# A change to a kernel

A Trainium2 kernel in raw Bass. Each change is traced through the code before it is run; then its result is given, and at the end why.

## The inputs

From the reference program:

~~~python
D_MODEL = 1024
BATCH = 1
SEQ = 512
DEPTH = 2
EPS = 1e-6
ROPE_THETA = 500000.0
Q_BLOCK = 128
D_FF = 2816
NEG_BIG = -1e30
FORCE_SCORE = 1e9
A_HEADS = 6
A_Q_RANK = 192
A_KV_RANK = 128
A_NOPE = 64
A_ROPE = 32
A_V = 64
B_HEADS = 6
B_KV_GROUPS = 2
B_HPG = B_HEADS // B_KV_GROUPS
B_DH = 64
B_ROT = B_DH // 4
CMP_LEN = 32
CMP_STRIDE = 16
SLC_LEN = 64
SLC_TOPN = 16
WINDOW = 512
C_HEADS = 4
C_DH = 32
C_ROT = C_DH // 4
MIX_WIDTH = A_HEADS * A_V + B_HEADS * B_DH + C_HEADS * 2 * C_DH
A_COLS = A_Q_RANK + A_KV_RANK + A_ROPE
B_COLS = B_HEADS * B_DH + 6 * B_KV_GROUPS * B_DH + 3 * B_HEADS
C_COLS = 3 * C_HEADS * 2 * C_DH
IN_COLS = A_COLS + B_COLS + C_COLS
DEPTH_2 = 1
D_MIX = D_MODEL
ATTN_HEAD_DIM = 64
ATTN_HEADS = (D_MIX // 2) // ATTN_HEAD_DIM
ATTN_WIDTH = ATTN_HEADS * ATTN_HEAD_DIM
DILATED_PATTERNS = ((128, 1), (512, 4), (2048, 16))
ALIBI_MAX_BIAS = 8.0
HGRN_KEY_DIM = 128
HGRN_VAL_DIM = 128
HGRN_HEADS = (D_MIX - ATTN_WIDTH) // HGRN_VAL_DIM
def setup_inputs(seed=0):
    out = dict(first_inputs(seed))
    for name, value in second_inputs(seed + 1).items():
        if name != "x":
            out[name + "_2"] = value
    return out
def setup_inputs(seed=0):
    import zlib
    import numpy as np
    out = dict(_drawn_inputs(seed))
    spreads = {}
    factors = {'ffn1_norm': 3.199,
     'mla_q_norm': 8.0,
     'mla_kv_norm': 5.676,
     'nsa_pe_k': 7.491,
     'diff_lk2': 2.71,
     'diff_sub_norm': 3.958,
     'ffn2_norm': 3.801,
     'norm1_w_2': 3.356,
     'attn_q_norm_w_2': 7.552,
     'attn_k_norm_w_2': 8.0,
     'hgrn_lb_fwd_2': 7.317,
     'hgrn_lb_bwd_2': 8.0,
     'hgrn_out_norm_w_2': 5.171,
     'norm2_w_2': 4.223}
    for name, (base, spread) in spreads.items():
        noise = np.random.default_rng([zlib.crc32(name.encode()), seed]).standard_normal(out[name].shape)
        drawn = base * np.exp(spread * noise) if base else spread * noise
        out[name] = jnp.asarray(drawn.astype(out[name].dtype))
    for name, factor in factors.items():
        out[name] = (out[name] * factor).astype(out[name].dtype)
    return out
~~~

## The kernel

This version passes the check below. Parts that the changes do not touch are left out, as marked.

~~~python
import math
import numpy as np
import concourse.bass as bass
from concourse import mybir
F32 = mybir.dt.float32
F32R = mybir.dt.float32r
BF16 = mybir.dt.bfloat16
I32 = mybir.dt.int32
ALU = mybir.AluOpType
ACT = mybir.ActivationFunctionType
AX = mybir.AxisListType
P = 128
D = 1024
T = 512
LAYERS = 2
KC = D // P
NT = T // P
D_FF = 2816
FFN_PAIRS = D_FF // P // 2
# ... lines 20 to 104 left out
    mult = np.zeros(dist.shape)
# ... lines 106 to 142 left out
def program(nc, ffn_w, mix_w, second_w, moe_w, x_in, pos_in, cols_in, rows_in, const_in, const2_in, out):
# ... lines 144 to 165 left out
    rms = sb("rms", T)
# ... lines 167 to 175 left out
    bank = [banks[:, b] for b in range(8)]
# ... lines 177 to 193 left out
    gate_scaled, silu_ready, hidden_ready = new("gate_scaled", "silu_ready", "hidden_ready")
    xg_ready, t14_ready, t_pool, step_pool = new("xg_ready", "t14_ready", "t_pool", "step_pool")
# ... lines 196 to 199 left out
    down_ready, down_used = new("down_ready", "down_used")
# ... lines 201 to 305 left out
    two_halves = lambda v: v.rearrange("p (a n) -> p a n", a=2)
# ... lines 307 to 311 left out
    in_turn = lambda w, sums: [w[0], sums[0], w[1], sums[1], sums[2], w[2], w[3]]
# ... lines 313 to 315 left out
    opens = lambda G: G % FFN_PAIRS == 0
    operand = lambda G, i: RAW[G % 2][FIRST[i]] if opens(G) else OPERAND[G % 2][i]
# ... lines 318 to 320 left out
    operand_lo = lambda G, i: RAW_LO[G % 2][FIRST[i]] if opens(G) else SECOND_LO_PART[G % 2] if second(G) and i == 0 else OPERAND_LO[G % 2][i]
    opened = lambda G: G // FFN_PAIRS + (not opens(G))
# ... lines 323 to 329 left out
    UPPER_HI, LOWER_HI = two_halves(upper_hi), two_halves(lower_hi)
    UPPER_LO, LOWER_LO = (two_halves(rounded(name, "mix", at, n))[:, :, 0:D] for name, at, n in (("upper_lo", 2048, 8192), ("lower_lo", 1024, 4096)))
# ... lines 332 to 335 left out
    UPPER, LOWER = two_halves(mix[:, 4096:6144]), two_halves(mix[:, 16384:18432])
# ... lines 337 to 339 left out
    V1 = [two_halves(ffn_more[:, T * n:T * n + T]) for n in range(2)]
    V15, C22 = two_halves(ffn_more[:, 1024:1536]), two_halves(ffn_more[:, 1536:2048])
    GATES = [ffn_more[:, 2048:2560], ffn_more[:, 2560:3072]]
    V16 = two_halves(GATES[1])
# ... lines 344 to 357 left out
    def x_ready(e, F, k):
        if F == 0:
            e.wait_ge(chunk_in[k], 16)
        elif F == 2:
            e.wait_ge(down_used, KC * FFN_PAIRS * F - KC + k + 1)
# ... lines 363 to 389 left out
    YS_LO = [rounded("outputs_low0", "const", C_BLK, T), rounded("outputs_low1", "rms", 0, T)]
# ... lines 391 to 518 left out
    def mla_groups(l):
        a = COL_MLAQ + 2 * l
        return [dict(src=[(CQ[:, 0], sq[:, 0]), (CQ[0:64, 1], sq[0:64, 1])], gain=[col(a), col(a + 1, slice(0, 64))], rms=QUERY_RMS, width=A_QR),
                dict(src=[(CKV[:, 0], MORE)], gain=[col(COL_MLAKV + l)], rms=MORE, width=128)]
# ... lines 523 to 531 left out
        cut = lambda t, X: t[X.start_partition():X.start_partition() + X.shape[0], :]
# ... lines 533 to 574 left out
    def _(sp):
# ... lines 576 to 583 left out
        def load_pair(G):
# ... lines 585 to 589 left out
            if opens(G):
# ... lines 591 to 594 left out
            if not opens(G):
# ... lines 596 to 695 left out
        for q in range(KC):
            sp.wait_ge(down_used, FFNS * FFN_PAIRS * KC + (PAIRS_OF_EXPERTS - 1) * KC + q + 1)
# ... lines 698 to 700 left out
    def _(pool):
# ... lines 702 to 704 left out
        def mixer_inputs(b):
            pieces_ = [j["piece"] for j in mixer_jobs(b) if j["piece"]]
            turns, done = turned_pairs(), c.at.get(rope_done.name, 0)
            def low(*list_):
                for n in list_:
                    q = pieces_[n]
                    pool.wait_ge(piece_high, c.next(piece_high))
                    pool.wait_ge(cos_done, c.made(cos_done))
                    pool.tensor_tensor(q["lo"], q["raw"], q["hi"].bitcast(F32), ALU.subtract).then_inc(piece_split, 1)
# ... lines 714 to 720 left out
            low(0, 1)
            low(2, 3, 4, 5, 6)
# ... lines 723 to 725 left out
            low(7)
# ... lines 727 to 732 left out
            low(8)
            cosine(2, 3, 4, 5, 6, 7)
            low(9)
            cosine(8, 9)
            low(10)
            cosine(10, 11)
            low(11, 12)
            cosine(12)
            low(13, 14)
            cosine(13)
            low(15)
            cosine(14)
            low(16)
            cosine(15)
            low(17)
# ... lines 748 to 762 left out
        def t3_difference(F):
            pool.wait_ge(xg_ready, 8 * F + 8)
            pool.wait_ge(t14_ready, 2 * F + 1)
            pool.tensor_tensor(T3, B22, B12, ALU.subtract).then_inc(t_pool, 1)
        def t2_difference(F):
            pool.wait_ge(x_low, lows_before(F) + 9)
            pool.tensor_tensor(T2, B22, T1, ALU.subtract).then_inc(t_pool, 1)
        def low_t3(F):
            pool.wait_ge(x_high, highs_before(F) + 10)
            pool.tensor_tensor(X_LO[5], T3, X_HI[5].bitcast(F32), ALU.subtract).then_inc(t_pool, 1)
        def low_t4(F):
            pool.wait_ge(x_high, highs_before(F) + 12)
            pool.tensor_tensor(X_LO[6], T4, X_HI[6].bitcast(F32), ALU.subtract).then_inc(t_pool, 1)
        def low(G, *list_):
            for i in list_:
                pool.wait_ge(w_high, turn(G, i) + 1)
                if not opens(G) and i < 3 and not (second(G) and i == 0):
                    pool.wait_ge(sum_ready, corners(G) + (4 if i == 2 else 3))
                if not opens(G) and i == 4:
                    pool.wait_ge(sum_ready, corners(G) + 4)
                pool.tensor_tensor(operand_lo(G, i), operand(G, i), operand_hi(G, i).bitcast(F32), ALU.subtract).then_inc(w_split, 1)
        def down_low(G, half):
            pool.wait_ge(d_high, 2 * G + half + 1)
            pool.tensor_tensor(W_DOWN_LO[half], STAGE[half], W_DOWN_HI[half].bitcast(F32), ALU.subtract).then_inc(down_split, 1)
        def corner_sums(G):
            pool.wait_ge(corner_copied, corners(G) + 4)
            pool.tensor_tensor(V15, V15, V1[G % 2], ALU.add).then_inc(corner_sum, 1)
        def step(ins):
            ins.then_inc(step_pool, c.one(step_pool))
            pool.wait_ge(step_pool, c.made(step_pool))
        def rope_angle(n):
            ang, rnd = SIN[n], SIN[2] if n < 2 else posf
            step(pool.tensor_scalar(ang, posf, cst(C_INV + n), 1.0, ALU.mult, ALU.mult))
            step(pool.tensor_scalar(rnd, ang, 1 / (2 * math.pi), ROUND, ALU.mult, ALU.add))
            step(pool.tensor_scalar(rnd, rnd, -ROUND, 1.0, ALU.add, ALU.mult))
        def rope_reduce(n, part):
            ang, tmp, rnd = SIN[n], COS[n], SIN[2] if n < 2 else posf
            step(pool.tensor_scalar(tmp, rnd, TWO_PI[part], 1.0, ALU.mult, ALU.mult))
            step(pool.tensor_tensor(ang, ang, tmp, ALU.subtract))
        def rope_ends(n):
            ang, tmp, rnd = SIN[n], COS[n], SIN[2] if n < 2 else posf
            step(pool.tensor_scalar(tmp, ang, math.pi / 2, 1.0, ALU.add, ALU.mult))
            step(pool.tensor_scalar(rnd, tmp, math.pi, -2 * math.pi, ALU.is_gt, ALU.mult))
            step(pool.tensor_tensor(tmp, tmp, rnd, ALU.add))
            pool.tensor_scalar(ang, ang, SIN_MAX, -SIN_MAX, ALU.min, ALU.max).then_inc(for_act, 1)
            pool.tensor_scalar(tmp, tmp, SIN_MAX, -SIN_MAX, ALU.min, ALU.max).then_inc(for_act, 1)
        def ffn(F):
            for j in range(FFN_PAIRS):
# ... lines 811 to 819 stand in the diff
                if j == 1:
                    down_low(G - 1, 1)
                corner_sums(G)
                if j == 1:
                    low_t3(F)
                low(G, 5)
                if j == 1:
                    low_t4(F)
                low(G, 6)
                if G not in LAST_OF_RUN:
                    low(G + 1, 0)
                down_low(G, 0)
                if G not in LAST_OF_RUN:
                    low(G + 1, 1, 2)
                down_low(G, 1)
# ... lines 835 to 847 stand in the diff
            for n in range(3, KC):
                out_low(lows[n])
            low(G, 0, 1, 2, 3)
        for l in range(LAYERS):
            b, F = l * per_layer, 2 * l
            if l == 0:
                low(0, 0, 1, 2, 3)
            else:
                low(FFN_PAIRS * F, 3)
            ffn(F)
            mixer_inputs(b)
            meet(pool, c, "pool")
            attention(mixer_pairs(), [j["piece"] for j in mixed_out(b + OUT_ITEM)])
            mixed(b + OUT_ITEM, F + 1)
            ffn(F + 1)
        pool.dma_start(table[:, 0:N_CONST2], const2_in).then_inc(second_in, 16)
        for n, q in enumerate([j["piece"] for j in second_jobs(base_second) if j["piece"]]):
            pool.wait_ge(piece_high, c.next(piece_high))
            pool.tensor_tensor(q["lo"], q["raw"], q["hi"].bitcast(F32), ALU.subtract).then_inc(piece_split, 1)
        pool.wait_ge(second_in, 16)
        meet(pool, c, "pool")
        attention(dilated_pairs())
        def total_less_cum(m):
            if m:
                pool.wait_ge(diag_mm, m)
            pool.wait_ge(log_ready, 2 * m + 2)
            pool.tensor_tensor(KSUM, pair(Z[0][:, m], NT), pair(Z[1][:, m], NT), ALU.add).then_inc(keys_ready, 1)
            for d in range(2):
                pool.wait_ge(scan_ready, c.next(scan_ready))
                pool.wait_ge(decay_ready, c.next(decay_ready, 0))
                pool.tensor_tensor(pair(DD[d][:, 0], NT), BC[d][:, :, P:P + 1].to_broadcast([P, NT, P]),
                                   cum(d), ALU.subtract).then_inc(diff_ready, 1)
        total_less_cum(0)
# ... lines 881 to 900 left out
    def _(act):
# ... lines 902 to 908 left out
        def high(G, *list_):
            for i in list_:
                n = turn(G, i)
                if opens(G):
                    raw_landed(act, G, FIRST[i])
                elif i in (0, 2, 6):
                    raw_landed(act, G)
                else:
                    act.wait_ge(sum_ready, corners(G) + (None, 1, None, 4, 3, 2)[i])
                if n >= 4:
                    act.wait_ge(strassen, 2 * n - 6)
                act.activation(operand_hi(G, i), operand(G, i), ACT.Copy).then_inc(w_high, 1)
# ... lines 921 to 934 left out
        def x_root(then=None):
            load_table(ACT.Sqrt)
            act.wait_ge(mean_ready, c.next(mean_ready))
            act.activation(rms, rms, ACT.Sqrt).then_inc(root_ready, 1)
            if then is not None:
                load_table(then)
        def x_parts(F, *list_):
            for k in list_:
                x_ready(act, F, k)
                v = slice(HALF * (k % 4), HALF * (k % 4) + HALF)
                act.activation((UPPER_HI if k < 4 else LOWER_HI)[:, :, v], two_halves(x[:, k]), ACT.Copy,
                               scale=col((COL_FFN1, COL_FFN2)[F % 2] + 8 * (F // 2) + k)).then_inc(x_high, 1)
        def x_gain(F, *list_):
            for k in list_:
                kk = HALF * (k % 4)
                act.activation((UPPER if k < 4 else LOWER)[:, :, kk:kk + HALF], two_halves(x[:, k]), ACT.Copy,
# ... lines 951 to 968 left out
        def high_t3(F):
            act.wait_ge(t_pool, 4 * F + 1)
            act.activation(X_HI[5], T3, ACT.Copy).then_inc(x_high, 1)
        def high_t2(F):
            act.wait_ge(t_pool, 4 * F + 2)
# ... lines 974 to 981 left out
        def corner(G, part, a):
            act.wait_ge(strassen, 2 * turn(G, part) + a + 1)
            if part == 0:
                act.activation(V1[G % 2][:, a], bank[a][:, 0:HALF], ACT.Copy).then_inc(corner_copied, 1)
            else:
                act.activation(V15[:, a], bank[a][:, HALF:T], ACT.Copy).then_inc(corner_copied, 1)
        def silu(G, f):
            act.wait_ge(gate_scaled, 2 * G + f + 1)
            act.activation(GATES[f], GATES[f], ACT.Silu).then_inc(silu_ready, 1)
        def mixed(b, F):
            lows, G = [j["piece"] for j in mixed_out(b)], FFN_PAIRS * F
            done = c.at.get(prod_ready.name, 0)
            def out_high(n):
                q = lows[n]
                if q["first"]:
                    arrived(q["item"])
                act.wait_ge(prod_ready, done + n - 2)
                act.activation(q["hi"], q["raw"], ACT.Copy).then_inc(piece_high, 1)
            for n in range(KC):
                if n + 3 < KC:
                    out_high(n + 3)
                if n == KC - 2:
                    high(G, 0)
                x_parts(F, n)
                if n == KC - 2:
                    high(G, 1)
                if n == KC - 1:
                    high(G, 2, 3)
                square(F, n)
                x_gain(F, n)
            c.skip(prod_ready, KC)
            c.skip(taken_dve, KC)
        def transposed(dst):
            for q in range(len(dst)):
                act.wait_ge(fold_ready, c.next(fold_ready))
                act.activation(dst[q], bank[4 + q % 2], ACT.Copy).then_inc(fold_copied, 1)
        def ffn(F):
            for j in range(FFN_PAIRS):
                G = FFN_PAIRS * F + j
                if j == 0:
# ... lines 1022 to 1041 stand in the diff
                high(G, 4)
                corner(G, 1, 0)
                corner(G, 1, 1)
                high(G, 5, 6)
                if G not in LAST_OF_RUN:
                    high(G + 1, 0)
                down_high(G, 0)
                if G not in LAST_OF_RUN:
                    high(G + 1, 1)
                silu(G, 0)
                if G not in LAST_OF_RUN:
                    high(G + 1, 2)
                if j == FFN_PAIRS - 1:
                    silu(G, 1)
                down_high(G, 1)
                if F == 0 and j == 4:
                    act.wait_ge(consts_in, 48)
                    act.activation(ident16, ident, ACT.Copy)
                    act.activation(tri16, cst(C_TRI, P), ACT.Copy)
                    act.activation(mask16[:, 2 * P:], cst(C_CMP, NT * N_CMP), ACT.Copy)
                if F == 0 and j == FFN_PAIRS - 1:
                    for m in range(3):
                        act.wait_ge(for_act, c.next(for_act))
                        act.activation(SIN[m], SIN[m], ACT.Sin, scale=cst(C_SIGN + m))
                        act.wait_ge(for_act, c.next(for_act))
                        last = act.activation(COS[m], COS[m], ACT.Sin)
                    last.then_inc(tables_ready, 1)
        def attention(pairs, PT, highs=(), behind=None):
            steps = NT * len(pairs)
            turns, sums = c.at.get(pT_ready.name, 0), c.at.get(pv_ready.name, 0)
            for a in range(steps + VALUES + 9):
                if highs and a in HIGHS_AT:
                    q = highs[HIGHS_AT.index(a)]
# ... lines 1075 to 1078 left out
                if 0 <= t < steps and pairs[t // NT]["bias"] is not None:
                    act.wait_ge(pT_ready, turns + 2 * t + 2)
                    act.wait_ge(pv_ready, max(sums + t - 2, 0))
# ... lines 1082 to 1094 left out
                if u:
                    act.wait_ge(pv_ready, sums + NT * (pairs.index(u) + 1))
# ... lines 1097 to 1104 left out
                if normed_pairs(pairs, a, 5):
                    act.wait_ge(o_mean, c.next(o_mean))
                    act.activation(rms, rms, ACT.Sqrt).then_inc(o_root, 1)
# ... lines 1108 to 1113 left out
        def mixer_inputs(l, b):
# ... lines 1115 to 1117 left out
            def high(*list_):
                for n in list_:
                    q = pieces_[n][1]
                    if q["first"]:
                        arrived(q["item"])
                    if n > 2:
                        act.wait_ge(prod_ready, done + pieces_[n - 3][0] + 1)
                    act.activation(q["hi"], q["raw"], ACT.Copy).then_inc(piece_high, 1)
# ... lines 1126 to 1136 left out
            high(0, 1, 2)
            for k in range(KC):
                x_part(k, COL_MIX + 8 * l, h_hi, down_used)
            for k in range(KC):
                x_square(k)
            high(3, 4)
            x_root()
            latents = queries["src"] + keys["src"]
            for n, (v, squares) in enumerate(latents):
                act.wait_ge(taken_dve, other + n + 1)
                act.activation(squares, v, ACT.Square).then_inc(mla_squared, 1)
                if n:
                    high(n + 4)
            for g in (queries, keys):
                act.wait_ge(mla_mean, c.next(mla_mean))
                act.activation(g["rms"], g["rms"], ACT.Sqrt).then_inc(mla_root, 1)
            high(7, 8)
# ... lines 1154 to 1156 left out
            high(9)
            take(*LATENT_JOBS[7:9])
            high(10)
            take(*LATENT_JOBS[9:11])
            high(11)
# ... lines 1162 to 1169 left out
            high(12, 13, 14)
            take_values(0)
            high(15, 16, 17)
# ... lines 1173 to 1177 left out
        def second_inputs(b):
# ... lines 1179 to 1181 left out
            sums, sums2 = c.at.get(x_summed.name, 0), c.at.get(x2_summed.name, 0)
            def high(n):
                q = pieces_[n][1]
                if q["first"]:
                    arrived(q["item"])
                if n == FEATURES:
                    act.wait_ge(head_sums, 8)
                elif n == FEATURES + 1:
                    act.wait_ge(prod_ready, done + FEATURES)
                elif n > FEATURES + 1:
                    act.wait_ge(prod_ready, done + pieces_[n - 1][0])
                elif 2 < n < FEATURES:
                    act.wait_ge(prod_ready, done + n - 2)
                act.activation(q["hi"], q["raw"], ACT.Copy).then_inc(piece_high, 1)
            def square(k):
                if k > 2:
                    act.wait_ge(x_summed, sums + max(k - 3, 1))
# ... lines 1199 to 1203 left out
            high(0)
            high(1)
            high(2)
            for k in range(KC):
                act.wait_ge(down_used, c.next(down_used))
# ... lines 1209 to 1211 left out
            high(3)
            high(4)
# ... lines 1214 to 1216 left out
            for n in range(FEATURES):
                if 1 < n < FEATURES - 3:
                    high(n + 3)
# ... lines 1220 to 1229 left out
                if n == 17:
                    high(FEATURES)
# ... lines 1232 to 1234 left out
            high(FEATURES + 1)
# ... lines 1236 to 1238 left out
            for n in range(FEATURES, len(jobs)):
                t, i = divmod(n - FEATURES, NT)
                if i == 0 and 0 < t < len(SECOND_TOKENS) - 1:
                    high(FEATURES + t + 1)
# ... lines 1243 to 1253 left out
        for l in range(LAYERS):
            b, F = l * per_layer, 2 * l
            if l == 0:
                for s in block_in:
                    c.skip(s, 16)
                high(0, 0)
                x_parts(0, 0, 1, 2, 3)
                high(0, 1)
                x_parts(0, 4, 5, 6, 7)
                high(0, 2, 3)
            else:
                high(FFN_PAIRS * F, 3)
# ... lines 1266 to 1268 left out
            c.skip(down_used, (FFN_PAIRS - 1) * KC)
# ... lines 1270 to 1274 left out
            c.skip(down_used, (FFN_PAIRS if l + 1 < LAYERS else FFN_PAIRS - 1) * KC)
# ... lines 1276 to 1306 left out
        def neighbours(m):
# ... lines 1308 to 1310 left out
            for d in range(2):
                act.activation(halves(LEVEL_KEYS[:, 0], 1)[d], halves(Z[d][:, m], 1)[d], ACT.Copy)
                act.activation(halves(rms, 1)[1 - d], halves(K2[d][:, m], 1)[1 - d], ACT.Exp).then_inc(decay_ready, 1)
# ... lines 1314 to 1320 left out
        def head_result(m):
            act.wait_ge(head_mm, m + 1)
            for i in range(NT):
                last = act.activation(rms[:, P * i:P * i + P], bank[7][:, P * i:P * i + P], ACT.Square,
# ... lines 1325 to 1434 left out
    def _(pe):
# ... lines 1436 to 1440 left out
        def first_pair(outs, parts, hi, lo, ready, sums=True):
            for k in range(KC):
                pe.wait_ge(x_high, c.next(x_high))
                for o, (w_hi, w_lo) in zip(outs, parts):
                    mm(o, w_hi(k), hi[:, k], start=k == 0, stop=False)
                    mm(o, w_lo(k), hi[:, k], start=False, stop=False)
            for n, (o, (w_hi, w_lo)) in enumerate(zip(outs, parts)):
# ... lines 1448 to 1452 left out
                if n == len(outs) - 1 and sums:
# ... lines 1454 to 1462 left out
        def mixer_inputs(l, b):
# ... lines 1464 to 1514 left out
            w = [ring[:, (b + CMP_ITEM + part) % SLOTS, :] for part in range(2)]
            for part in range(2):
                arrived(b + CMP_ITEM + part)
# ... lines 1518 to 1521 left out
            for i in range(CMP_LEN):
                for part in range(2):
                    for g in range(B_GROUPS):
                        s = slice(64 * g, 64 * g + 64)
                        last = mm(bank[6 + g][64 * part:64 * part + 64, 0:33], w[part][s, 64 * i:64 * i + 64],
                                  KB[s, part, i:i + CMP_STRIDE * 32 + 1:CMP_STRIDE], start=i == 0, stop=i == CMP_LEN - 1)
# ... lines 1528 to 1547 left out
        def mixed(b):
# ... lines 1549 to 1552 left out
            def terms(n, at):
                for a in at:
                    if n == 0:
                        pe.wait_ge(o_done, freed + a + 1)
                    for part, (w, r) in enumerate(jobs[n]["terms"][3 * order[a]:3 * order[a] + 3]):
                        last = mm(bank[OUT_BANKS[n]], w, r, start=a + part == 0, stop=a + part == KC + 1)
# ... lines 1559 to 1585 left out
        def second_inputs(b):
# ... lines 1587 to 1595 left out
            first_pair([bank[n] for n in range(2)], sides, h_hi, h_lo, (prod_ready, prod_ready), sums=False)
            for n, j in enumerate(jobs):
                if n > 1:
                    if j["piece"]:
                        pe.wait_ge(piece_split, c.next(piece_split))
                    if n > 5:
                        taken(n - 6)
                    o = bank[n % 6][:, 0:j["n"]]
                    for k, (w, r) in enumerate(j["terms"]):
                        last = mm(o, w, r, start=k == 0, stop=k == len(j["terms"]) - 1)
                    last.then_inc(prod_ready, 1)
                if n == 2:
                    x_sums()
                    pe.wait_ge(x2_summed, KC - 1)
                    mm(bank[6], ones, SQ_SUM2, start=True, stop=True).then_inc(sums2_ready, 1)
                if 8 <= n < 16:
                    pe.wait_ge(head_squared, n - 7)
                    pe.wait_ge(head_mean, max(n - 9, 0))
                    if n < 10:
                        pe.wait_ge(root_ready, c.next(root_ready, 0) + 1 + LAYERS * 3)
                    mm(bank[6 + n % 2], cst(C_BLK, P), HEAD_SQ[(n - 8) % 6], start=True, stop=True).then_inc(head_sums, 1)
                if n == FEATURES - 1:
                    pe.wait_ge(head_mean, 8)
                    for i in range(NT):
                        last = mm(bank[6][:, i:i + 1], rms[0:1, P * i:P * i + P], ones[0:1, 0:1], start=True, stop=True)
                    last.then_inc(column_ready, 1)
            c.skip(taken_dve, FEATURES)
            c.skip(taken_act, NT * len(SECOND_TOKENS))
        def ffn(F):
            for j in range(FFN_PAIRS):
                G = FFN_PAIRS * F + j
                inside = 4 if j == FFN_PAIRS - 1 else KC
                def first_product(i):
                    w_hi, w_lo = operand_hi(G, i), operand_lo(G, i)
                    v_hi, v_lo = (UPPER_HI, UPPER_LO) if i < 2 else (LOWER_HI, LOWER_LO)
                    pe.wait_ge(w_split, turn(G, i) + 1)
# ... lines 1632 to 1640 stand in the diff
                            s, v = slice(T * a + P * k, T * a + P * k + P), slice(HALF * k, HALF * k + HALF)
                            mm(o, w_hi[:, s], v_hi[:, :, v], start=i < 2 and k == 0, stop=False)
                            mm(o, w_lo[:, s], v_hi[:, :, v], start=False, stop=False)
                        for k in range(KC // 2):
                            if a == 0 and i in (0, 2):
                                pe.wait_ge(x_low, lows_before(F) + 2 * i + k + 1)
                            s, v = slice(T * a + P * k, T * a + P * k + P), slice(HALF * k, HALF * k + HALF)
                            last = mm(o, w_hi[:, s], v_lo[:, :, v], start=False, stop=i > 1 and k == KC // 2 - 1)
                        last.then_inc(strassen, 1)
                def product(i):
                    w_hi, w_lo = operand_hi(G, i), operand_lo(G, i)
                    v_hi, v_lo = (quarter(v[i]) for v in (X_HI, X_LO))
                    pe.wait_ge(w_split, turn(G, i) + 1)
                    if j == 1 and i in (1, 4, 5, 6):
                        pe.wait_ge(x_high, highs_before(F) + {1: 9, 4: 11, 5: 10, 6: 12}[i])
                        if i < 5:
                            pe.wait_ge(x_low, lows_before(F) + {1: 9, 4: 10}[i])
# ... lines 1658 to 1669 stand in the diff
                        for k in range(KC // 2):
                            s = slice(T * a + P * k, T * a + P * k + P)
                            mm(o, w_hi[:, s], v_lo[:, k], start=i in (0, 4) and k == 0, stop=False, skip_group_check=True)
                            mm(o, w_hi[:, s], v_hi[:, k], start=False, stop=False, skip_group_check=True)
                            last = mm(o, w_lo[:, s], v_hi[:, k], start=False, stop=k == KC // 2 - 1, skip_group_check=True)
                        last.then_inc(strassen, 1)
                def down(G, *list_):
                    g = HIDDEN[G % 2]
                    for q in list_:
                        if q == 0:
                            pe.wait_ge(hidden_ready, 2 * G + 2)
                        if q % 4 == 0:
                            pe.wait_ge(down_split, 2 * G + 1 + q // 4)
                        if KC * G + q > 3:
                            pe.wait_ge(down_used, KC * G + q - 3)
                        for f in range(2):
                            s = slice(T * f + P * (q % 4), T * f + P * (q % 4) + P)
                            w_hi, w_lo = W_DOWN_HI[q // 4][:, s], W_DOWN_LO[q // 4][:, s]
                            mm(bank[4 + q % 4], w_hi, g[:, f, 1], start=f == 0, stop=False)
                            mm(bank[4 + q % 4], w_hi, g[:, f, 0], start=False, stop=False)
                            last = mm(bank[4 + q % 4], w_lo, g[:, f, 0], start=False, stop=f == 1)
                        last.then_inc(down_ready, 1)
                if j == 0:
                    for i in range(4):
                        first_product(i)
                        if i == (1 if F else 2):
                            x_sums(FFN_SQUARES[F % 2][1])
                    continue
                product(0)
                product(1)
                product(2)
                down(G - 1, 0, 1)
                product(3)
# ... lines 1703 to 1713 left out
            c.skip(down_used, KC * FFN_PAIRS)
# ... lines 1715 to 1839 left out
        def terms(n, ks):
            for k in ks:
                for part, (w, r) in enumerate(outs[n]["terms"][3 * k:3 * k + 3]):
                    last = mm(bank[SECOND_BANKS[n]], w, r, start=k + part == 0, stop=k + part == KC + 1)
# ... lines 1844 to 1898 left out
        def gather(q, i, s, o):
            c0, c1 = GATHERS[s]
            for part, H in enumerate((HTOK_HI, HTOK_LO)):
                last = mm(o[:, 0:c1 - c0], H[:, i, P * q:P * q + P], CHOICE[i][:, c0:c1], start=i + part == 0, stop=i + part == NT)
# ... lines 1903 to 1918 left out
        def scatter(p):
# ... lines 1920 to 1924 left out
            for q in range(KC):
                if q % 4 == 0:
                    pe.wait_ge(y_copied, c.next(y_copied))
                if p or q >= 3:
                    pe.wait_ge(down_used, c.next(down_used, 1, lag=3))
                else:
                    c.skip(down_used, 1)
# ... lines 1932 to 1968 left out
        for p in range(PAIRS_OF_EXPERTS):
            for n in range(EXPERT_STEPS):
# ... lines 1971 to 1984 left out
                if n == SPREAD_STEP:
                    if p:
                        pe.wait_ge(down_used, c.next(down_used, 0))
# ... lines 1988 to 1996 left out
    def _(dve):
        c = Count()
        V = nc.vector
        def step(ins):
            ins.then_inc(step_dve, c.one(step_dve))
            dve.wait_ge(step_dve, c.made(step_dve))
# ... lines 2003 to 2011 left out
        def x_scale():
            dve.wait_ge(sums_ready, c.next(sums_ready))
            V.tensor_scalar(rms, bank[7], 1.0 / D, EPS, ALU.mult, ALU.add).then_inc(mean_ready, 1)
            dve.wait_ge(root_ready, c.next(root_ready))
            step(V.reciprocal(rms, rms))
        def second_inputs():
# ... lines 2018 to 2028 left out
            step(V.tensor_scalar(rms, FINAL_RMS, EPS, None, ALU.mult))
            dve.wait_ge(sums2_ready, 1)
            V.scalar_tensor_tensor(rms, bank[6], 1.0 / D, rms, ALU.mult, ALU.add).then_inc(mean_ready, 2)
            dve.wait_ge(root_ready, c.next(root_ready, 2))
            step(V.reciprocal(rms, rms))
# ... lines 2034 to 2038 left out
            for n, X in enumerate(SECOND_FEATURES):
                dve.wait_ge(prod_ready, done + n + 1)
                V.tensor_tensor(X, bank[n % 6], rms, ALU.mult).then_inc(taken_dve, 1)
# ... lines 2042 to 2070 left out
        def mixer_inputs(l):
# ... lines 2072 to 2074 left out
            def take(*list_):
                for n in list_:
# ... lines 2077 to 2081 left out
                    for r, dst in jobs[n]["dst"]:
                        V.scalar_tensor_tensor(dst, bank[n % 4][r, 0:jobs[n]["n"]], jobs[n]["scale"] or 1.0, rms[r, :],
# ... lines 2084 to 2123 left out
            for n, g in enumerate(groups):
                dve.wait_ge(mla_sums, c.next(mla_sums))
                V.tensor_scalar(g["rms"], bank[6 + n], 1.0 / g["width"], EPS, ALU.mult, ALU.add).then_inc(mla_mean, 1)
            for g in groups:
                dve.wait_ge(mla_root, c.next(mla_root))
                step(V.reciprocal(g["rms"], g["rms"]))
                for (v, squares), gain in zip(g["src"], g["gain"]):
                    V.scalar_tensor_tensor(v, v, gain, g["rms"][0:v.shape[0], :], ALU.mult, ALU.mult).then_inc(mla_normed, 1)
# ... lines 2132 to 2192 left out
        def sums(G, *list_):
            first, w = corners(G), RAW[G % 2]
            s1, s4, s2 = (EVEN_SUMS, ODD_SUMS)[G % 2]
            for n in list_:
                if n == 0:
                    raw_landed(dve, G)
                    V.tensor_tensor(s1, w[2], w[3], ALU.add).then_inc(sum_ready, 1)
                elif n == 1:
                    raw_landed(dve, G)
                    V.tensor_tensor(w[2], w[0], w[2], ALU.subtract).then_inc(sum_ready, 1)
                elif n == 2:
                    dve.wait_ge(sum_ready, first + 1)
                    V.tensor_tensor(s2, s1, w[0], ALU.subtract).then_inc(sum_ready, 1)
                else:
                    raw_landed(dve, G)
                    dve.wait_ge(sum_ready, first + 3)
                    V.tensor_tensor(s4, w[1], s2, ALU.subtract).then_inc(sum_ready, 1)
        def x_lows(F, *list_):
            for k in list_:
                dve.wait_ge(x_high, highs_before(F) + k + 1)
                v = slice(HALF * (k % 4), HALF * (k % 4) + HALF)
                lo, hi = (UPPER_LO, UPPER_HI) if k < 4 else (LOWER_LO, LOWER_HI)
                V.scalar_tensor_tensor(lo[:, :, v], two_halves(x[:, k]), col((COL_FFN1, COL_FFN2)[F % 2] + 8 * (F // 2) + k),
                                       hi[:, :, v].bitcast(F32), ALU.mult, ALU.subtract).then_inc(x_low, 1)
        def make_t1(F):
            dve.wait_ge(xg_ready, 8 * F + 4)
            V.tensor_tensor(T1, B12, B11, ALU.subtract).then_inc(t14_ready, 1)
        def low_t1(F):
            dve.wait_ge(x_high, highs_before(F) + 9)
            V.tensor_tensor(X_LO[1], T1, X_HI[1].bitcast(F32), ALU.subtract).then_inc(x_low, 1)
        def make_t4(F):
            dve.wait_ge(t_pool, 4 * F + 2)
            V.tensor_tensor(T4, B21, T2, ALU.subtract).then_inc(t14_ready, 1)
        def low_t2(F):
            dve.wait_ge(x_high, highs_before(F) + 11)
            V.tensor_tensor(X_LO[4], T2, X_HI[4].bitcast(F32), ALU.subtract).then_inc(x_low, 1)
        def square_sum(F, *list_):
            x_sum(*list_, squares=FFN_SQUARES[F % 2][0], total=FFN_SQUARES[F % 2][1])
        def first_corner(G, a):
            dve.wait_ge(strassen, 2 * turn(G, 4) + a + 1)
            dve.wait_ge(corner_copied, corners(G) + 1 + a)
            V.tensor_tensor(V16[:, a], bank[2 + a][:, 0:HALF], V1[G % 2][:, a], ALU.add).then_inc(corner_added, 1)
        def last_corner(G, a):
            dve.wait_ge(corner_sum, corners(G) // 4 + 1)
            dve.wait_ge(strassen, 2 * turn(G, 5) + a + 1)
            V.tensor_tensor(C22[:, a], bank[2 + a][:, 0:HALF], V15[:, a], ALU.add).then_inc(corner_added, 1)
        def upper_right(G, a):
            dve.wait_ge(corner_added, corners(G) + 1 + a)
            step(V.tensor_tensor(bank[a][:, HALF:T], bank[a][:, HALF:T], V16[:, a], ALU.add))
# ... lines 2242 to 2248 stand in the diff
            V.tensor_tensor(g[:, 1], product, g[:, 0].bitcast(F32), ALU.subtract).then_inc(hidden_ready, 1)
# ... lines 2250 to 2263 stand in the diff
            V.tensor_tensor(GATES[1][:, HALF:T], C22[:, 0], rms[:, HALF:T], ALU.mult)
# ... lines 2265 to 2280 stand in the diff
                if G:
                    dve.wait_ge(down_used, KC * (G - 1) + q + 1)
                V.scalar_tensor_tensor(x[:, q], bank[4 + q % 4], 0.5, x[:, q], ALU.mult, ALU.add).then_inc(down_used, 1)
        def ffn(F):
            for j in range(FFN_PAIRS):
# ... lines 2286 to 2304 stand in the diff
                    sums(G + 1, 3)
                    low_t2(F)
                    if F == 0:
                        dve.wait_ge(consts_in, 48)
                        V.tensor_copy(posf, posf.bitcast(I32))
                    continue
                second_gate(G - 1)
                second_hidden(G - 1)
                if G not in LAST_OF_RUN and not opens(G + 1):
                    sums(G + 1, 0, 1, 2, 3)
                add(G - 1, 0, 1, 2, 3)
                if j < FFN_PAIRS - 1:
                    first_corner(G, 0)
                    first_corner(G, 1)
                    upper_right(G, 0)
                    first_gate(G)
                    add(G - 1, 4)
                    upper_right(G, 1)
                    first_scaled(G)
                    add(G - 1, 5)
                    last_corner(G, 0)
                    first_hidden(G)
                    last_corner(G, 1)
                    parts(G, 0, bank[1])
                    add(G - 1, 6, 7)
                    continue
                first_corner(G, 0)
                upper_right(G, 0)
                first_corner(G, 1)
                first_gate(G)
                upper_right(G, 1)
                first_scaled(G)
                last_corner(G, 0)
                first_hidden(G)
                last_corner(G, 1)
                parts(G, 0, bank[1])
# ... lines 2341 to 2349 left out
            c.one(down_used, KC * FFN_PAIRS)
# ... lines 2351 to 2362 left out
        def attention(pairs, PT, factor=1.0, gain=None, behind=None):
            steps = NT * len(pairs)
            sums, turns = c.at.get(pv_ready.name, 0), c.at.get(pT_ready.name, 0)
# ... lines 2366 to 2387 left out
            def copied(a):
# ... lines 2389 to 2392 left out
                dve.wait_ge(pv_ready, max(sums + a - 2, 0))
                V.tensor_copy(PT[0:t["rows"], a % 3, :, 0:P * t["blocks"]], banks[0:t["rows"], 2:4, 0:P * t["blocks"]]).then_inc(pT_copied, 1)
            def result(u):
# ... lines 2396 to 2399 left out
                elif u["to"] >= 6:
                    dve.wait_ge(pv_ready, sums + NT * (pairs.index(u) + 1))
# ... lines 2402 to 2405 left out
            for a in range(steps + VALUES + 9):
# ... lines 2407 to 2418 left out
                if u:
                    dve.wait_ge(o_sums, c.next(o_sums))
                    V.tensor_scalar(rms, bank[4 + u["at"] % 2], 1.0 / (64 * factor ** 2), EPS / factor ** 2, ALU.mult, ALU.add).then_inc(o_mean, 1)
                    c.skip(o_done)
                for part in range(NT):
                    u = normed_pairs(pairs, a, 6 + part)
                    if u:
                        if part == 0:
                            dve.wait_ge(o_root, c.next(o_root))
                        cut = slice(P * part, P * part + P)
                        step(V.reciprocal(rms[:, cut], rms[:, cut]))
                        raw = KCc[:, u["to"] - 6, cut]
                        last = V.scalar_tensor_tensor(raw, raw, gain, rms[:, cut], ALU.mult, ALU.mult)
                        if part == NT - 1:
# ... lines 2433 to 2465 left out
        for m in range(H_HEADS):
# ... lines 2467 to 2474 left out
            def product(n):
# ... lines 2476 to 2480 left out
                if w == 1:
                    V.tensor_tensor(LEVEL_QUERIES[:, at], HQ[:, m], rms, ALU.mult).then_inc(lvl_ready, 1)
# ... lines 2483 to 2580 left out
        best, work, chosen, place = small[0:16, 256:264], rms[0:16, :], mix[0:16, 0:T], mix[0:16, T:2 * T]
# ... lines 2582 to 2611 left out
        def moe_add():
            for q in range(KC):
                dve.wait_ge(down_ready, c.next(down_ready))
                dve.wait_ge(down_used, c.made(down_used, lag=KC - 1))
                V.tensor_tensor(x[:, q], bank[5 + q % 3], x[:, q], ALU.add).then_inc(down_used, c.one(down_used))
# ... lines 2617 to 2637 left out
def kernel(**inputs):
# ... lines 2639 to 2647 left out
    def units(wg, wu, wd):
        n = wg.shape[1] // P
        up = [w.reshape(KC, P, n, P).transpose(2, 1, 0, 3).reshape(n, P, D) for w in (wg, wu)]
        return np.concatenate(up + [wd.reshape(n, P, D)], axis=2)
    def ffn_pairs(wg, wu, wd):
        up = np.stack([wg, wu]).reshape(2, 2, KC // 2, P, FFN_PAIRS, 2, P).transpose(4, 3, 5, 1, 0, 2, 6).reshape(FFN_PAIRS, P, 4 * D)
        down = wd.reshape(FFN_PAIRS, 2, P, 2, T).transpose(0, 2, 3, 1, 4).reshape(FFN_PAIRS, P, 2 * D)
        return np.concatenate([up, down], axis=2)
# ... lines 2656 to 2668 left out
    for l in range(LAYERS):
# ... lines 2670 to 2675 left out
        parts = [full(a_cols), np.concatenate(kv[0:3], 1), qb, np.concatenate([kv[4], kv[3], kv[5]], 1), wc[:, :384], wc[:, 384:]]
# ... lines 2677 to 2684 left out
        tiles = [tiled(v) for v in parts]
# ... lines 2686 to 2726 left out
~~~

## The check

Each version is built for the chip and then run in the instruction-level simulator with its race detector on. The run must end, and the outputs must be finite and agree with the reference within bounds. A version can fail by a data race, a semaphore race, a deadlock, NaN or inf, wrong values, a read of memory that it has not written, or a refusal by the build. The simulator fills memory that was never written with NaN and refuses most reads of bytes that still belong to an earlier tile.

## Change 1, to the kernel above

~~~diff
--- before.py
+++ after.py
@@ -811,9 +811,13 @@
                 G = FFN_PAIRS * F + j
                 if j == 0:
                     low(G + 1, 0)
+                    if F == 0:
+                        low(G + 1, 1)
                     t3_difference(F)
                     t2_difference(F)
-                    low(G + 1, 1, 2)
+                    if F:
+                        low(G + 1, 1)
+                    low(G + 1, 2)
                     down_low(G, 0)
                     continue
                 low(G, 3, 4)
@@ -835,13 +839,12 @@
                 if F == 0 and j == 1:
                     pool.wait_ge(consts_in, 48)
                     pool.tensor_tensor(G12, cols[:, COL_FINAL:COL_FINAL + KC], cols[:, COL_N1:COL_N1 + KC], ALU.mult)
+                if F == 0 and j in (1, 4, 7):
+                    rope_angle(j // 3)
                 if F == 0 and j in (2, 5, 8):
-                    rope_angle(j // 3)
-                    rope_reduce(j // 3, 0)
+                    for part in range(3):
+                        rope_reduce(j // 3, part)
                 if F == 0 and j in (3, 6, 9):
-                    rope_reduce(j // 3 - 1, 1)
-                    rope_reduce(j // 3 - 1, 2)
-                if F == 0 and j in (4, 7, 10):
                     rope_ends(j // 3 - 1)
         def mixed(b, F):
             lows, G = [j["piece"] for j in mixed_out(b)], FFN_PAIRS * F
@@ -1022,20 +1025,23 @@
                     high(G + 1, 0)
                     load_table(ACT.Sqrt)
                     high_t1(F)
+                    high(G + 1, 1)
                     act.wait_ge(mean_ready, c.next(mean_ready))
                     act.activation(rms, rms, ACT.Sqrt).then_inc(root_ready, 1)
                     load_table(ACT.Silu)
+                    high(G + 1, 2)
                     high_t3(F)
                     silu(G, 0)
-                    high(G + 1, 1)
                     high_t2(F)
-                    high(G + 1, 2)
                     down_high(G, 0)
+                    corner(G + 1, 0, 0)
+                    corner(G + 1, 0, 1)
                     high_t4(F)
                     continue
                 high(G, 3)
-                corner(G, 0, 0)
-                corner(G, 0, 1)
+                if j > 1:
+                    corner(G, 0, 0)
+                    corner(G, 0, 1)
                 silu(G - 1, 1)
                 if j == 1:
                     down_high(G - 1, 1)
@@ -1632,9 +1638,11 @@
                     if i == 0 and F % 2:
                         pe.wait_ge(taken_dve, OUT_TAKEN[F // 2] + KC)
                     for a in range(2):
-                        if i < 2 and G:
-                            pe.wait_ge((gate_scaled, hidden_ready)[a], 2 * G - 1 + i)
-                        o = two_halves(bank[a + 2 * (i % 2)])
+                        if i == 0 and G:
+                            pe.wait_ge((gate_scaled, hidden_ready)[a], 2 * G)
+                        if i == 1 and G:
+                            pe.wait_ge(down_used, KC * G - 4 + a + 1)
+                        o = two_halves(bank[2 + a + 2 * (i % 2)])
                         for k in range(KC // 2):
                             if a == 0 and i in (0, 2):
                                 pe.wait_ge(x_high, highs_before(F) + 2 * i + k + 1)
@@ -1658,12 +1666,12 @@
                         else:
                             pe.wait_ge(t_pool, 4 * F + i - 2)
                     for a in range(2):
-                        if i == 0:
+                        if i == 0 and j > 1:
                             pe.wait_ge((gate_scaled, hidden_ready)[a], 2 * G - 1)
                         if i in (1, 2):
                             pe.wait_ge(corner_copied, corners(G) + 2 * i - 1 + a)
                         if i == 4:
-                            pe.wait_ge((gate_scaled, hidden_ready)[a], 2 * G)
+                            pe.wait_ge((gate_scaled, hidden_ready)[a], 2 * G if j > 1 else 2 * G - 1)
                         if i in (5, 6):
                             pe.wait_ge(corner_added, corners(G) + 2 * i - 9 + a)
                         o = bank[a + (2 if i > 3 else 0)][:, HALF:T] if i in (1, 3) else bank[a + (2 if i > 3 else 0)][:, 0:HALF]
@@ -2242,7 +2250,7 @@
         def first_gate(G):
             if opens(G):
                 dve.wait_ge(strassen, 2 * turn(G, 2) + 1)
-            V.tensor_tensor(GATES[0], bank[0], rms, ALU.mult).then_inc(gate_scaled, 1)
+            V.tensor_tensor(GATES[0], bank[2 if opens(G) else 0], rms, ALU.mult).then_inc(gate_scaled, 1)
         def parts(G, f, product):
             g = HIDDEN[G % 2][:, f]
             step(V.tensor_copy(g[:, 0], product))
@@ -2250,14 +2258,16 @@
         def first_scaled(G):
             if opens(G):
                 dve.wait_ge(strassen, 2 * turn(G, 2) + 2)
-            step(V.tensor_tensor(bank[1], bank[1], rms, ALU.mult))
+            up = bank[3 if opens(G) else 1]
+            step(V.tensor_tensor(up, up, rms, ALU.mult))
         def first_hidden(G):
             dve.wait_ge(silu_ready, 2 * G + 1)
-            step(V.tensor_tensor(bank[1], bank[1], GATES[0], ALU.mult))
+            up = bank[3 if opens(G) else 1]
+            step(V.tensor_tensor(up, up, GATES[0], ALU.mult))
         def second_gate(G):
             dve.wait_ge(strassen, pair_done(G) - 1)
             if opens(G):
-                V.tensor_tensor(GATES[1], bank[2], rms, ALU.mult).then_inc(gate_scaled, 1)
+                V.tensor_tensor(GATES[1], bank[4], rms, ALU.mult).then_inc(gate_scaled, 1)
                 return
             dve.wait_ge(corner_added, corners(G) + 3)
             step(V.tensor_tensor(bank[2][:, 0:HALF], bank[2][:, 0:HALF], V1[G % 2][:, 0], ALU.add))
@@ -2265,16 +2275,17 @@
             V.tensor_tensor(GATES[1][:, 0:HALF], bank[2][:, 0:HALF], rms[:, 0:HALF], ALU.mult).then_inc(gate_scaled, 1)
         def second_hidden(G):
             dve.wait_ge(strassen, pair_done(G))
+            up = bank[5 if opens(G) else 3]
             if opens(G):
-                step(V.tensor_tensor(bank[3], bank[3], rms, ALU.mult))
+                step(V.tensor_tensor(up, up, rms, ALU.mult))
             else:
                 dve.wait_ge(corner_added, corners(G) + 4)
                 step(V.tensor_tensor(bank[3][:, 0:HALF], bank[3][:, 0:HALF], V1[G % 2][:, 1], ALU.add))
                 V.tensor_tensor(bank[3][:, HALF:T], C22[:, 1], rms[:, HALF:T], ALU.mult)
                 step(V.tensor_tensor(bank[3][:, 0:HALF], bank[3][:, 0:HALF], rms[:, 0:HALF], ALU.mult))
             dve.wait_ge(silu_ready, 2 * G + 2)
-            step(V.tensor_tensor(bank[3], bank[3], GATES[1], ALU.mult))
-            parts(G, 1, bank[3])
+            step(V.tensor_tensor(up, up, GATES[1], ALU.mult))
+            parts(G, 1, up)
         def add(G, *list_):
             for q in list_:
                 dve.wait_ge(down_ready, KC * G + q + 1)
@@ -2286,19 +2297,21 @@
                 G = FFN_PAIRS * F + j
                 if j == 0:
                     make_t1(F)
+                    sums(G + 1, 0, 1)
+                    if F % 2 == 0:
+                        sums(G + 1, 2)
                     dve.wait_ge(sums_ready, c.next(sums_ready))
                     V.tensor_scalar(rms, bank[7], 1.0 / D, EPS, ALU.mult, ALU.add).then_inc(mean_ready, 1)
                     low_t1(F)
                     dve.wait_ge(root_ready, c.next(root_ready))
                     step(V.reciprocal(rms, rms))
+                    if F % 2:
+                        dve.wait_ge(t_pool, 4 * F + 2)
+                        sums(G + 1, 2)
                     first_gate(G)
                     first_scaled(G)
-                    sums(G + 1, 0, 1)
-                    if F % 2:
-                        dve.wait_ge(t_pool, 4 * F + 2)
-                    sums(G + 1, 2)
                     first_hidden(G)
-                    parts(G, 0, bank[1])
+                    parts(G, 0, bank[3])
                     make_t4(F)
                     if F % 2:
                         dve.wait_ge(t14_ready, 2 * F + 2)
~~~

### Trace

1. The diff, in order.
 - Pool `ffn`, j == 0: for F == 0, `low(G+1,1)` moves ahead of `t3_difference` and `t2_difference`. Touches `w_split`, `t_pool`.
 - Pool rope: angle at j 1, 4, 7; all three reductions at 2, 5, 8; ends at 3, 6, 9. Touches SIN, COS, `posf`, `for_act`.
 - ACT, j == 0: `high(G+1,1)` and `high(G+1,2)` move earlier, and `corner(G+1,0,a)` comes before `high_t4`. Touches V1, banks 0/1, `corner_copied`.
 - PE `first_product`: banks 2,3 (even i) and 4,5 (odd i), with new waits.
 - PE `product`: waits for i == 0 and i == 4 change when j == 1.
 - DVE: the opening pair reads banks 2, 3, 4, 5.
 - DVE, j == 0: `sums(G+1,...)` moves earlier.

2. Pool at F=0: can `low(1,1)` block `t3_difference` in a cycle? It waits for `w_high` turn(1,1)+1 = 6 and `sum_ready` corners+3. DVE issues sums 0, 1, 2 right after `make_t1` when F is even. ACT `high(1,1)` needs `sum_ready` +1 and `strassen` 2*5-6 = 4, meaning products 0 and 1 are done. Those use w_split values made earlier by `low(0,0,1,2,3)`. Neither needs `t_pool`, so there is no cycle.

3. F odd: DVE delays sums 2 until `t_pool` 4F+2. Pool reaches t2 before `low(G+1,1)`, since the F != 0 branch keeps that call after it. t2 waits for `x_low` +9 from `low_t1`, which DVE issues earlier. ACT's `high(G+1,1)` needs only sum +1, which comes before the mean. Root, reciprocal and first gate then proceed. At F=2 sums 2 is early and `low(23,1)` is after t2, which is also acyclic.

4. DVE now needs `raw_landed` for G+1 before the mean. Could SP hold that load for something behind the root? ACT's `high(G+1,0)` already waits for the same load ahead of its Sqrt activation, so such a dependence would have blocked the root before the change. This closes.

5. Rope: who orders Pool's read of `posf` at j=1 after DVE's unsignalled `tensor_copy(posf, ...)` at j=0? Pool at j=1 runs `low(G+1,1,2)` with G+1=2 before the rope lines, and waits for `sum_ready` corners(2)+4. DVE issues those sums at j=1, after the copy. The Trainium skill gives VectorE a strict FIFO and has an op start after the pipe empties, so the increment follows the copy. `cst(C_INV)` is covered by the `consts_in` 48 wait in the same Pool trip.

6. Rope trips: n=0 uses j 1, 2, 3; n=1 uses 4, 5, 6; n=2 uses 7, 8, 9. The shared `SIN[2]` is rewritten at 4, after ends(0) at 3. At 7 it becomes the angle, after ends(1) at 6. The six `for_act` increments still come in order 0, 1, 2, before ACT uses them at j=10. Arithmetic and steps are unchanged.

7. Opening banks. Products 0 and 2 accumulate in 2,3; products 1 and 3 in 4,5. `start=i < 2 and k == 0` and the stop at i > 1 fit that pairing. First gate waits for `strassen` 2*turn(G,2)+1 and reads bank 2; scaled waits for +2 and reads bank 3. Second gate and hidden wait for pair_done-1 and pair_done and read 4 and 5. `parts` is given 3 and 5. All four match; while DVE reads bank 2, PE has moved to 3, 4 or 5.

8. Are the banks free at entry? At G=22, i=0: gate_scaled 44 and hidden_ready 44 are the second halves of pair 21, the last readers of banks 2 and 3. At i=1: down_used 8*22-4+a+1 = 173 and 174. Pair 21's q=4 in bank 4 gives 8*21+5 = 173 and q=5 in bank 5 gives 174. Exact. At F odd, `taken_dve` up to OUT_TAKEN+KC precedes the first matmul, covering the mixer outputs. At G=0 no FFN use precedes.

9. Second pair, product 0 in banks 0,1 with no wait. The last FFN users are pair G-2's first gate and hidden, counts 2G-3. At F=2, `first_product(0)` of G-1 waited on the same PE queue for 2(G-1) in both semaphores, which is larger. At F odd, the `taken_dve` wait stands there. At F=0 there is no earlier FFN user.

10. Product 4 in banks 2,3 at j=1 waits for 2G-1 in gate_scaled and hidden_ready. For opening pair G-1 these are first gate (2(G-1)+1) and the end of `parts` on bank 3, so both have been read. `down(G-1,0)` into bank 4 waits for hidden_ready 2(G-1)+2, after `parts(...,1,bank[5])`; bank 4 was read earlier on DVE. Bank 5 is covered by that wait too.

11. Early corner on ACT: does PE reach product 0 of G+1 without anything ACT does after the corner? It needs first products 2 and 3, whose operands were split earlier, and `w_split` turn(G+1,0)+1. It needs no T4 and no later ACT output. `high_t4` waits behind it, but only `low_t4` on Pool and product 6 need it. There is no hang.

12. Corner hazards: V1[(G+1)%2] was last read by pair G-1 in second gate and hidden. PE's entry waits on 2G include those reads, and the corner waits on a later `strassen`. Products 1 and 2 wait for `corner_copied` +1+a and +3+a, still in count order because the j=1 calls are skipped. PE writes bank 1 while ACT may read bank 0, which are different banks.

13. Earlier sums: the old place followed the root wait and `strassen` of product 2, and for sums 0 and 1 those orders are gone. Does s1 or s2 overlap the square totals, or RAW_LO of the opening pair? For j >= 2 the printed code writes sums for G+1 once pair G-1 is done, so normal operands of G are disjoint; the last FFN's G-1 is done here as well. The F-odd alias of s2 keeps its t_pool wait. The lines defining EVEN_SUMS, ODD_SUMS, RAW_LO and FFN_SQUARES are left out, so this remains open without a printed fault.

14. Semaphore order: `sum_ready`, `gate_scaled`, `w_high` and `w_split` keep one incrementing engine and their sequence. The in-place w[2] update still follows s1's read of w[2] on DVE.

15. Weighing: no printed line yields a cycle, a wrong bank or a wrong count. The riskiest new access is PE's write to banks 4,5 in `first_product(1)`, closed by `down_used` KC*G-4+a+1. The residual doubt is hidden aliasing of the earlier sums. The forecast is that the version passes.

Verdict before the run: it passes the check (chance of passing: 75 in 100).

### Result

The version passed the check. It also gave the right result on a Trainium2 chip.

## Why change 1 passed

A near version deadlocked:

~~~text
DeadlockException: Deadlock detected!
simulate(): machine quiescent with 52 timeline(s) still parked — deadlock:
  core 0 I-138: parked on SemWait { wait: SyncWait { sync_type: semaphore, id: 142, ant_name: Some("down_split"), wait_mode: sem_ge_imm, wait_value: Some(1), wait_reg: None }, receive_overhead_ns: 0 }
  core 0 I-25916: parked on SemWait { wait: SyncWait { sync_type: semaphore, id: 148, ant_name: Some("silu_ready"), wait_mode: sem_ge_imm, wait_value: Some(1), wait_reg: None }, receive_overhead_ns: 7 }
[cut]
~~~

From that version to this one:

~~~diff
--- before.py
+++ after.py
@@ -813,9 +813,10 @@
                     low(G + 1, 0)
                     if F == 0:
-                        low(G + 1, 1, 2)
+                        low(G + 1, 1)
                     t3_difference(F)
                     t2_difference(F)
                     if F:
-                        low(G + 1, 1, 2)
+                        low(G + 1, 1)
+                    low(G + 1, 2)
                     down_low(G, 0)
                     continue
@@ -2298,4 +2299,6 @@
                     make_t1(F)
                     sums(G + 1, 0, 1)
+                    if F % 2 == 0:
+                        sums(G + 1, 2)
                     dve.wait_ge(sums_ready, c.next(sums_ready))
                     V.tensor_scalar(rms, bank[7], 1.0 / D, EPS, ALU.mult, ALU.add).then_inc(mean_ready, 1)
@@ -2305,5 +2308,5 @@
                     if F % 2:
                         dve.wait_ge(t_pool, 4 * F + 2)
-                    sums(G + 1, 2)
+                        sums(G + 1, 2)
                     first_gate(G)
                     first_scaled(G)
~~~

The opening FFN pair of F=0 could most easily break in Pool's order. `low(G + 1, 2)` waits for `sum_ready` at `corners(G) + 4` (here G is the second pair), so all four sums are needed. DVE issues the fourth, `sums(G + 1, 3)`, only after `make_t4(F)`, which waits for `t_pool` 2, the increment of `t2_difference(0)`. The version that passed runs t3 and t2 before `low(G + 1, 2)`, and i=1, which needs three sums, goes ahead of them.

The near version issued `low(G + 1, 1, 2)` before both differences. Pool then waits for the fourth sum while holding back `t_pool` 1 and 2. ACT stops at `high_t3`, ahead of `silu(G, 0)`, so DVE's `first_hidden(0)` waits for `silu_ready` 1, matching I-25916. `down_low(0, 0)` comes later on Pool, so `down_split` stays below 1, which fits I-138; which engine that is the message does not say. Pool and ACT fall in the cut part, so their place in the cycle is read from the code.

The rule is the code's own: a wait must not precede, on its queue, an increment that its producer needs. The earlier `sums(G + 1, 2)` is not needed to break this cycle; that edit alone is not run.

The trace in hindsight. No step decided the real risk. Step 2 tests `low(1,1)`, which needs three sums, and closes with "there is no cycle"; `low(G + 1, 2)`, needing four behind `make_t4`, is never followed, in step 3 either. Step 3 says "needs only sum +1": `high` also waits for `strassen` at `2 * n - 6`, which step 2 counts as 4 for n=5. Step 5 leans on the pipe emptying, though the skill page warns that this is no data-visibility fence; the `step` waits in `second_hidden` lie between the copy and those sums. Step 7 says that PE has moved to banks 3, 4 or 5 while DVE reads bank 2, but its list is too short: `product(0)` of the second pair has no wait on `gate_scaled` at j == 1, so PE may be in banks 0 and 1 as well. Bank 2 is still safe, because product 4 waits for `gate_scaled` at 2G-1. The counts 173 and 174 in step 8 and 2G-3 in step 9 recount correctly. Step 13 rested on left-out buffer definitions; the pass found no fault there in the simulator, and the chip result was right.

To carry over. When a low-part or similar wait moves ahead of other work on an in-order queue, take each index of the call separately, find its exact count, and check that the increment meeting that count does not sit behind something the delayed work produces.
